# A change to a kernel

A Trainium2 kernel in Tile. Each change is traced through the code before it is run; then its result is given, and at the end why.

## The inputs

From the reference program:

~~~python
D_MODEL = 1024
BATCH = 1
SEQ = 256
DEPTH = 2
GRID_W = 64
CTX_LEN = 256
CHUNK = 128
GM_HEADS = 4
GM_HD = 64
GM_W = GM_HEADS * GM_HD
ATT_HEADS = 8
KV_HEADS = 2
HEAD_DIM = 64
Q_PER_KV = ATT_HEADS // KV_HEADS
ATT_W = ATT_HEADS * HEAD_DIM
KV_W = KV_HEADS * HEAD_DIM
WINDOW = 128
ROPE_BASE = 10000.0
SSM_HEADS = 4
SSM_HD = 64
SSM_W = SSM_HEADS * SSM_HD
SSM_GROUPS = 2
SSM_STATE = 128
BC_W = SSM_GROUPS * SSM_STATE
CONV_K = 5
XBC_W = SSM_W + 2 * BC_W
MIX_W = GM_W + ATT_W + SSM_W
IN_SIZES = (GM_W, GM_W, ATT_W, KV_W, KV_W, SSM_W, XBC_W, 2 * SSM_HEADS)
IN_W = 2 * GM_W + ATT_W + 2 * KV_W + SSM_W + XBC_W + 2 * SSM_HEADS
D_FF = 2816
N_EXPERTS = 8
TOP_K = 2
N_DENSE = (DEPTH + 1) // 2
N_MOE = DEPTH // 2
EPS = 1e-6
kernel_name = "hybrid_parallel_mixer_dit_trunk"
~~~

The reference program's inputs, by name, type and shape:

~~~text
x: float32 [1, 256, 1024]
c: float32 [1, 1024]
ctx: float32 [1, 256, 1024]
c_ctx: float32 [1024]
w_mod: float32 [2, 1024, 6144]
b_mod: float32 [2, 6144]
norm1_g: float32 [2, 1024]
norm2_g: float32 [2, 1024]
w_in: float32 [2, 1024, 2312]
w_out: float32 [2, 1024, 1024]
gm_v_g: float32 [2, 256]
gm_ws: float32 [2, 4, 128, 128]
gm_bs: float32 [2, 4, 128]
att_q_g: float32 [2, 64]
att_k_g: float32 [2, 64]
att_sink: float32 [2, 8]
ssm_conv_w: float32 [2, 5, 768]
ssm_conv_b: float32 [2, 768]
ssm_dt_bias: float32 [2, 2, 4]
ssm_a_log: float32 [2, 2, 4]
ssm_d: float32 [2, 4]
ssm_norm_g: float32 [2, 256]
ffn_w_gate: float32 [1, 1024, 2816]
ffn_w_up: float32 [1, 1024, 2816]
ffn_w_down: float32 [1, 2816, 1024]
moe_router: float32 [1, 1024, 8]
moe_w_gate: float32 [1, 8, 1024, 2816]
moe_w_up: float32 [1, 8, 1024, 2816]
moe_w_down: float32 [1, 8, 2816, 1024]
~~~

## The kernel

This version passes the check below. Parts that the changes do not touch are left out, as marked.

~~~python
import contextlib
from contextlib import ExitStack
import numpy as np
import concourse.bass as bass
import concourse.tile as tile
from concourse import mybir
F32 = mybir.dt.float32
F32R = mybir.dt.float32r
I32 = mybir.dt.int32
U32 = mybir.dt.uint32
AF = mybir.ActivationFunctionType
ALU = mybir.AluOpType
AX = mybir.AxisListType.X
PSUM = bass.MemoryType.PSUM
P = 128
D = 1024
KB = D // P
# ... lines 18 to 21 left out
NE = 8
# ... lines 23 to 25 left out
EPS = 1e-6
# ... lines 27 to 38 left out
NPARAM = 0
for _n, _w in (("b_mod", 2 * 48), ("g1", 2 * KB), ("g2", 2 * KB), ("conv_w", 2 * 6 * CONV_K), ("conv_b", 2 * 6),
               ("qg", 2), ("kg", 2), ("ssm_d", 2 * 2), ("ssm_g", 2 * 2), ("dt_bias", 2 * 8), ("a_log", 2 * 8),
               ("sink", 2 * 8)):
# ... lines 43 to 72 left out
    row, col = (t // 64).astype(f32), (t % 64).astype(f32)
# ... lines 74 to 83 left out
def pack(inp):
# ... lines 85 to 93 left out
    cT = np.zeros((P, KB, 38), f32)
    cT[:, :, 6] = a["c_ctx"].reshape(KB, P).T
    cT[:, :, 7] = a["c"][0].reshape(KB, P).T
    o["cT"] = cT
    o["consts"] = shape_constants()
    par = np.zeros((P, NPARAM), f32)
    def put(name, v):
        s, w = PARAMS[name]
        par[:, s:s + w] = v.reshape(P, w)
# ... lines 103 to 111 left out
    for n, src in (("dt_bias", "ssm_dt_bias"), ("a_log", "ssm_a_log"), ("sink", "att_sink")):
        put(n, np.broadcast_to(a[src].reshape(1, 16), (P, 16)))
    o["params"] = par
# ... lines 115 to 135 left out
    for j, n in enumerate(("moe_w_gate", "moe_w_up")):
        gu[:, :, :, :, :, j] = a[n][0].reshape(NE, 2, 4, P, NCH, 256).transpose(0, 4, 1, 3, 2, 5)
    mo[:, :, 2] = a["moe_w_down"][0].reshape(NE, NCH, 2, P, D).transpose(0, 1, 3, 2, 4).reshape(NE, NCH, P, 2048)
# ... lines 139 to 174 left out
def until(cond):
    while not cond():
        yield 0.5
class Weights:
# ... lines 179 to 184 left out
        self.raw, self.hl, self.at = {}, {}, {}
        self.land, self.ready = {}, {}
        self.queue = self.splits = 0.0
    def _load(self):
# ... lines 189 to 191 left out
        if isinstance(src, tuple):
            _, p, c, j = src
            src = net.d["moe"][0, c, j] if p == NE - 1 else net.d["moe"][bass.ds(net.expert(p), 1), c, j].rearrange("e p f -> p (e f)")
        pool, bufs = self.ring[self.at_ring]
        self.at_ring = (self.at_ring + 1) % len(self.ring)
        t = pool.tile([P, WW if pool is net.wp else 2048], F32, tag="raw", name="wraw", bufs=bufs)
        net.nc.sync.dma_start(t[:, :width], src)
        self.raw[i] = t
        self.at[i] = net.o.clk
# ... lines 201 to 207 left out
    def _split(self, halves=2):
# ... lines 209 to 216 left out
        if not self.half:
            n = self.nsplit % self.nhi
            self.nsplit += 1
            pool, bufs = (net.wp, 2) if n < 2 else (net.mp, self.nhi - 2)
            ww = WW if pool is net.wp else 2048
# ... lines 222 to 227 left out
        for h in range(self.half, min(n, self.half + halves)):
            cs = slice(width // n * h, width // n * (h + 1))
            nc.scalar.activation(hi[:, cs], t[:, cs], AF.Copy)
            nc.vector.tensor_tensor(lo[:, cs], t[:, cs], hi[:, cs].bitcast(F32), op=ALU.subtract)
# ... lines 232 to 261 left out
    def get(self, key):
        i = self.i_get
        assert self.items[i][0] == key, (self.items[i][0], key)
        self.i_get += 1
        self.advance(i)
        assert self.i_split > i, key
        if self.net.routed:
            self.net.o.clk = max(self.net.o.clk, self.ready[i] if self.items[i][3] else self.land[i])
        return self.hl[i] if self.items[i][3] else self.raw[i]
# ... lines 271 to 285 left out
class Net:
# ... lines 287 to 291 left out
    def dump(self, name, ap, src=slice(None)):
        if name in self.dbg:
            self.nc.sync.dma_start(self.dbg[name][:, src] if src != slice(None) else self.dbg[name], ap)
# ... lines 295 to 298 left out
    def bank(self, name="ps"):
        return self.pp.tile([P, 512], F32, tag="c", name=name, bufs=self.nc_banks)
# ... lines 301 to 304 left out
    def mm(self, out, l, r, start, stop):
        n = 1
        for x in r.shape[1:]:
            n *= x
        f = 1 if (l.dtype == F32R and n >= 256) else 4
        self.o.clk += f * max(n, 64) * 0.000422 + 0.002
        self.nc.tensor.matmul(out, l, r, start=start, stop=stop)
# ... lines 312 to 315 left out
    def c(self, name, a=0, b=None):
        o, w = CONSTS[name]
        t, o = (self.const, o) if o < NKEEP else (self.consta, o - NKEEP)
        return t[:, o + a:o + (w if b is None else b)]
    def par(self, name, a=0, b=None):
        o, w = PARAMS[name]
        return self.params[:, o + a:o + (w if b is None else b)]
    def col(self, name, i):
        o, _ = PARAMS[name]
        return self.params[:, o + i:o + i + 1]
    def rsqrt(self, ps, scale, n):
        nc = self.nc
        v, l, e = self.G(name="rs_v"), self.G(name="rs_l"), self.G(name="rs_e")
        nc.scalar.activation(v[:, :n], ps, AF.Identity, bias=self.eps, scale=scale)
        self.act_fn(l[:, :n], v[:, :n], AF.Ln)
        self.act_fn(e[:, :n], l[:, :n], AF.Exp, scale=-0.5)
# ... lines 332 to 335 left out
    def rsqrt_narrow(self, s, scale, n):
        nc = self.nc
        v, t, e = self.small([P, n], "nv"), self.small([P, n], "nl"), self.small([P, n], "ne")
        nc.vector.tensor_scalar(v, s, scale, EPS, op0=ALU.mult, op1=ALU.add)
        self.act_fn(t, v, AF.Ln)
        self.act_fn(e, t, AF.Exp, scale=-0.5)
# ... lines 342 to 345 left out
    def act_fn(self, out, in_, func, **kw):
        if func in (AF.Ln, AF.Exp):
            if self.table != "lnexp":
                self.load_table()
            self.table = "lnexp"
        else:
            self.table = func
        self.last_act = self.nc.scalar.activation(out, in_, func, **kw)
    def load_table(self):
        ins = getattr(self.last_act, "ins", self.last_act)
        if ins is None:
# ... lines 357 to 363 left out
    def mods(self, l, ns):
        ps = self.bulk("modp")
        for i, n in enumerate(ns):
# ... lines 367 to 369 left out
            halves = [self.w.get(("mod", l, n, h)) for h in range(2)]
            for h in range(2):
                for g in range(4):
                    self.mm(ps[32 * g:32 * g + 32, :], self.csil[:, 2 * g + h, 6 - 2 * i:38 - 2 * i],
# ... lines 374 to 378 left out
        rows = self.G(name="modrows")
        self.nc.scalar.activation(rows, ps, AF.Copy)
        self.o.spawn(self.mods_end(l, ns, rows), 1)
        yield
    def mods_end(self, l, ns, rows):
        nc = self.nc
        yield 0.8
        pt = self.bank("modt")
        for j in range(4):
            self.tp(pt[:, P * j:P * j + P], rows[:, P * j:P * j + P])
        m = self.modT[l]
        src = pt.rearrange("p (b g m) -> p b m g", b=4, g=4)
        for i, n in enumerate(ns):
            nc.vector.tensor_reduce(m[:, 4 * n:4 * n + 4, :], src[:, :, 2 * i:2 * i + 2, :], axis=AX, op=ALU.add)
        a, b = 4 * ns[0], 4 * ns[-1] + 4
        nc.vector.tensor_tensor(m[:, a:b, :], m[:, a:b, :],
                                self.par("b_mod", 48 * l + a, 48 * l + b).unsqueeze(2).to_broadcast([P, b - a, 2]), op=ALU.add)
        self.mods_done |= {(l, n) for n in ns}
    def norm(self, l, which, xready, halves=False):
# ... lines 398 to 406 left out
        last = KB - 2 if halves else KB
        for k in range(last):
            yield from until(lambda: all((k, s) in xready for s in range(2)))
# ... lines 410 to 419 left out
        m = self.modT[l]
        sc = None
# ... lines 422 to 426 left out
        def apply(ks, s, r):
            cs = slice(256 * s, 256 * s + 256)
            for k in ks:
                u = self.G(name="nu")
                nc.vector.scalar_tensor_tensor(u[:, cs], self.xT[k][:, cs], sc[:, k, s:s + 1], r, op0=ALU.mult, op1=ALU.mult)
                sh = m[:, a + k, s:s + 1]
                hi, lo = his[k][:, cs], los[k][:, cs]
                nc.scalar.activation(hi, u[:, cs], AF.Identity, bias=sh)
                if k % 2:
                    nc.scalar.activation(u[:, cs], u[:, cs], AF.Identity, bias=sh)
                    nc.gpsimd.tensor_tensor(lo, u[:, cs], hi.bitcast(F32), op=ALU.subtract)
                else:
                    nc.vector.scalar_tensor_tensor(lo, u[:, cs], sh, hi.bitcast(F32), op0=ALU.add, op1=ALU.subtract)
        if halves:
            for s in (1, 0):
                yield from until(lambda: all((k, s) in xready for k in (KB - 2, KB - 1)))
                c0 = 256 * s
                sq = sums(KB - 1, c0, c0 + 256)
                if s == 1:
# ... lines 446 to 448 left out
                    r1 = self.rsqrt(ps[:, c0:c0 + 256], 1.0 / D, 256)[:, :256]
                    if mods_in():
                        sc = self.scales(l, which)
            if sc is None:
                yield from until(mods_in)
                sc = self.scales(l, which)
# ... lines 455 to 458 left out
            r0 = self.rsqrt(ps[:, :256], 1.0 / D, 256)[:, :256]
# ... lines 460 to 464 left out
        r = self.rsqrt(ps, 1.0 / D, T)
        yield from until(mods_in)
        sc = self.scales(l, which)
# ... lines 468 to 472 left out
    def scales(self, l, which):
        sc = self.small([P, KB, 2], "sc")
        gain = self.par("g1" if which == 0 else "g2", KB * l, KB * l + KB)
        self.nc.vector.scalar_tensor_tensor(sc, self.modT[l][:, 24 * which + 8:24 * which + 16, :], 1.0,
                                            gain.unsqueeze(2).to_broadcast([P, KB, 2]), op0=ALU.add, op1=ALU.mult)
        return sc
# ... lines 479 to 492 left out
    def pair(self, l, ch, names, act, t0s):
        w = self.w.get(("win", l, ch))
        ps = [self.bulk(n) for n in names]
        if l == 1 and t0s == (0, 0) and self.fresh:
            self.fresh = False
            for a, b in ((CTX, T), (0, CTX)):
                yield from self.project([(ps[j][:, a:b], w, self.blockcol(j), a, b - a) for j in range(2)], act)
        else:
            yield from self.project([(ps[j][:, :T - t0s[j]], w, self.blockcol(j), t0s[j], T - t0s[j]) for j in range(2)], act)
        self.w.done()
        self.ps = ps
    def mixer_fg(self, l):
# ... lines 505 to 508 left out
        self.gvg = self.ka.tile([P, 256], F32, tag="gvg", name="gvg")
        self.gws = self.ka.tile([P, 4, P], F32, tag="gws", name="gws")
        self.gbs = self.ka.tile([P, 2, P], F32, tag="gbs", name="gbs")
        if l == 0:
            nc.sync.dma_start(self.const[:, 2 * P:], self.d["consts"][:, 2 * P:NKEEP])
            self.consta = self.ka.tile([P, NCONST - NKEEP], F32, name="consta")
            nc.sync.dma_start(self.consta, self.d["consts"][:, NKEEP:])
# ... lines 516 to 518 left out
        o.wait(lambda: self.act is not None)
# ... lines 520 to 530 left out
        for i, it in enumerate(order):
            if it == "m":
                ms.append(n)
                n += 1
                if len(ms) == 4 or order[i + 1:i + 2] != ["m"]:
                    yield from self.mods(l, ms)
                    ms = []
            else:
                yield from getattr(self, "fg_" + it.rstrip("0123"))(l, act, y0, *map(int, it[len(it.rstrip("0123")):]))
    def fg_kv(self, l, act, y0):
        yield from self.pair(l, 4, ("kp", "vp"), act, (0, 0))
# ... lines 542 to 546 left out
    def fg_q(self, l, act, y0, c):
        yield from self.pair(l, 2 + c, ("qp", "qp"), act, (y0, y0))
# ... lines 549 to 555 left out
    def fg_g(self, l, act, y0):
        nc = self.nc
        w = self.w.get(("wgd", l))
        dtp = self.small([P, TB, 8], "dtraw")
        for tp in range(2):
            g = self.G(name="gv") if tp >= y0 // CTX else None
            for i in range(2):
                t = 2 * tp + i
                ps = self.bulk("gvp")
                yield from self.gmlp_v(act, w, t, ps)
                nc.vector.tensor_copy(dtp[:, t, :], ps[:, 256:GD])
                if g is not None:
# ... lines 568 to 571 left out
    def fg_z(self, l, act, y0):
        yield from self.pair(l, 5, ("zp", "zp"), act, (y0, y0))
        self.sz = self.evac("z", y0)
    def fg_x(self, l, act, y0, c):
        c0 = CTX if (c == 2 and l == 1) else 0
        yield from self.pair(l, 6 + c, ("xbcp", "xbcp"), act, (c0, c0))
        for j in range(2):
            self.conv(2 * c + j, self.ps[j], c0)
        if all(t is not None for t in self.xbc):
# ... lines 581 to 583 left out
    def fg_u(self, l, act, y0):
        yield from self.pair(l, 0, ("gup", "gup"), act, (y0, y0))
# ... lines 586 to 594 left out
    def silus(self):
        yield 5.0
        sz = self.sz
        for t, c0 in zip(self.xbc, (0, 0, 0, 0, self.y0, self.y0)):
            self.act_fn(t[:, c0:], t[:, c0:], AF.Silu)
        self.late = True
        if sz is None:
            yield from until(lambda: self.sz is not None)
            yield 1.0
            sz = self.sz
        for z in sz:
            self.act_fn(z[:, self.y0:], z[:, self.y0:], AF.Silu)
        self.zdone = True
    def attentions(self, bs):
        for b in bs:
            yield from self.attention(b)
    def outproj(self, l):
# ... lines 612 to 615 left out
        def split():
            for i in order:
                yield from until(lambda: self.mix[i] is not None)
# ... lines 619 to 621 left out
                self.dump(f"mix{l}_{i}", self.mix[i][:, y0:], slice(y0, T))
# ... lines 623 to 627 left out
    def outproj_fg(self, l, his, los, order, lat_only):
        o, y0 = self.o, self.y0
        o.wait(lambda: len(his) == 8)
        if lat_only:
            self.kax.close()
            self.mk = self.pools.enter_context(self.tc.tile_pool(name="mk", bufs=1, side="right", reuse_waits="tile"))
# ... lines 634 to 636 left out
        for ch in range(4):
            w = self.w.get(("wout", l, ch))
            ps = [self.bulk("op") for _ in range(2)]
            cuts = ((CTX, T), (0, CTX)) if ch == 3 and not lat_only else ((y0, T),)
            for a, b in cuts:
                yield from self.project([(ps[j][:, a - y0:b - y0], w, self.blockcol(j, order), a, b - a) for j in range(2)], (his, los))
# ... lines 643 to 645 left out
    def residual(self, l, which, k, ps, y0, streams=(0, 1)):
        nc = self.nc
        for s in streams[y0 // CTX:]:
            xs = self.xT[k][:, 256 * s:256 * s + 256]
            nc.vector.scalar_tensor_tensor(xs, ps[:, 256 * s - y0:256 * s - y0 + 256], self.modT[l][:, 8 * which + k, s:s + 1], xs,
                                           op0=ALU.mult, op1=ALU.add)
            self.xready.add((k, s))
    def conv(self, blk, ps, c0):
# ... lines 654 to 659 left out
        acc = self.G(name="convacc")
        av = acc.rearrange("p (s t) -> p s t", t=256)[:, s0:, :]
        o = (l * 6 + blk) * CONV_K
        mid = CONV_K // 2
        nc.scalar.activation(acc[:, c0:], ps[:, :T - c0], AF.Identity, bias=self.col("conv_b", l * 6 + blk), scale=self.col("conv_w", o + mid))
        for t in (0, 1, 3, 4):
            nc.vector.scalar_tensor_tensor(av, xp[:, s0:, t:t + 256], self.col("conv_w", o + t), av, op0=ALU.mult, op1=ALU.add)
        self.xbc[blk] = acc
    def head_norm(self, ps, n, gcol):
# ... lines 669 to 674 left out
        pm = self.bank("hms")
# ... lines 676 to 680 left out
    def rope(self, dst):
        nc = self.nc
        pr = self.bank("rot")
# ... lines 684 to 698 left out
    def make_k(self, ps):
# ... lines 700 to 707 left out
        pw = self.bank("ksw")
        self.mm(pw, self.c("swap"), t, True, True)
        kd = [self.G(name=f"kd{i}") for i in range(2)]
        for kv in range(2):
            a, b = slice(64 * kv, 64 * kv + 64), slice(64 - 64 * kv, P - 64 * kv)
# ... lines 713 to 716 left out
    def make_v(self, vraw):
        yield 1.0
        pv = self.bank("vt")
# ... lines 720 to 725 left out
    def attention(self, b):
        nc, l, y0 = self.nc, self.l, self.y0
        kv = b // 2
        yield from until(lambda: self.k is not None and self.v is not None and self.q[b] is not None)
        qT, kd, vtok = self.q[b], self.k[kv], self.v
        out = self.G(name="att")
        hs = slice(8 * l + 2 * b, 8 * l + 2 * b + 2)
        def scores(s, qb):
# ... lines 734 to 737 left out
            for h in range(2):
                ps = self.pp.tile([P, 512], F32, tag="n", name="S", bufs=1) if h == self.SN else self.bank("S")
# ... lines 740 to 745 left out
            nm = self.small([P, 2], "nm", bufs=4)
            nc.vector.scalar_tensor_tensor(nm, mx, -0.125, self.nsink[:, hs], op0=ALU.mult, op1=ALU.min)
# ... lines 748 to 750 left out
            for h in range(2):
                p = self.G(name="prob")
                self.act_fn(p[:, :nk], S[h][:, :nk], AF.Exp, bias=nm[:, h:h + 1], scale=0.125, accum_out=sm[:, h:h + 1])
                pr.append(p)
            nc.vector.tensor_tensor(es, nm, self.nsink[:, hs], op=ALU.subtract)
            self.act_fn(es, es, AF.Exp)
# ... lines 757 to 761 left out
        def turned(s, qb, pr, PT):
            nk = 256 if s == 0 else 512
            for h in range(2):
                pt = self.bank("PTp")
# ... lines 766 to 770 left out
        def values(s, PT):
            po = self.bank("pv")
# ... lines 773 to 794 left out
    def gmlp_v(self, act, w, t, ps):
        whi, wlo = w
        his, los = act
        ts = slice(P * t, P * t + P)
        for k in range(KB):
            ws = slice(GD * k, GD * k + GD)
# ... lines 801 to 816 left out
    def gmlp_s(self):
        nc, y0 = self.nc, self.y0
        yield from until(lambda: self.late and self.zdone and all(t is not None for t in self.vh[y0 // CTX:]))
        gus, vh = self.gus, self.vh
        yield 1.0
        for t in vh[y0 // CTX:]:
            self.act_fn(t, t, AF.Gelu_apprx_tanh)
        for t in gus:
            self.act_fn(t[:, y0:], t[:, y0:], AF.Gelu_apprx_tanh)
        for t in range(y0 // CTX, 2):
            yield from self.gmlp_norm(vh[t])
        yield 4.0
        nt = (T - y0) // P
        for b in range(2):
            gu = gus[b]
            ps = self.bank("gs")
# ... lines 833 to 843 left out
    def ssd_dt(self, dtp):
        nc, l = self.nc, self.l
        x = self.small([P, TB, 8], "dtx")
        nc.vector.tensor_tensor(x, dtp, self.par("dt_bias", 8 * l, 8 * l + 8).unsqueeze(1).to_broadcast([P, TB, 8]), op=ALU.add)
        z = self.small([P, TB, 8], "dtz")
        nc.scalar.activation(z, x, AF.Abs)
        self.act_fn(z, z, AF.Exp, scale=-1.0)
# ... lines 851 to 864 left out
        nc.vector.tensor_tensor(da, dt, self.acoef[:, 8 * l:8 * l + 8].unsqueeze(1).to_broadcast([P, TB, 8]), op=ALU.mult)
        yield 6.5
        ps = self.bank("acp")
# ... lines 868 to 875 left out
        self.act_fn(eal, tot, AF.Exp)
        w = self.small([P, TB, 8], "wend", bufs=1)
        nc.vector.tensor_tensor(w, tot, ac, op=ALU.subtract)
        self.act_fn(w, w, AF.Exp)
# ... lines 880 to 882 left out
    def ssd(self):
        nc, l, y0 = self.nc, self.l, self.y0
        xbc = self.xbc
        yield from until(lambda: self.dtv is not None and self.late)
# ... lines 887 to 889 left out
        for lst, src in ((xt, 0), (bt, 2)):
            for pair in range(2):
                pt = self.bank("tok")
# ... lines 893 to 901 left out
        def scaled(src, coef, tb, d, name):
            o = self.ka.tile([P, 256], F32, tag=name, name=name, bufs=3)
# ... lines 904 to 908 left out
        for i in range(4):
# ... lines 910 to 914 left out
            xw = [scaled(xt, w, tbs[d], d, "xw") for d in range(2)]
            yield 2.0
            for d in range(2):
                tb = tbs[d]
                ps = self.bank("st")
                for g in range(2):
                    self.mm(ps[:, P * g:P * g + P], tok(bt, tb)[:, P * g:P * g + P], xw[d][:, P * g:P * g + P], True, True)
                S = self.ka.tile([P, 256], F32, tag="S", name="S", bufs=7)
                if prev[d] is None:
# ... lines 924 to 930 left out
        for tb in range(y0 // P, TB):
            ts = slice(P * tb, P * tb + P)
            yield 0.1
            pg = self.bank("Gp")
# ... lines 935 to 937 left out
            for d in range(2):
                tri = self.c("tri_b" if d else "tri_f")
                pa = self.bank("acB")
                for h in range(4):
                    self.mm(pa[:, P * h:P * h + P], da[:, tb, 4 * d + h:4 * d + h + 1].to_broadcast([P, P]), tri, True, True)
                gm = self.ka.tile([P, 2, P], F32, tag="gmask", name="gmask", bufs=2)
# ... lines 944 to 948 left out
                self.act_fn(seg, seg, AF.Exp)
# ... lines 950 to 955 left out
                if S is not None:
                    ce = self.G(name="ce")
                    self.act_fn(ce, pa, AF.Exp)
# ... lines 959 to 963 left out
            py = self.bank("y")
            for b in range(2):
                for i, (a, m) in enumerate(terms):
# ... lines 967 to 974 left out
    def ssd_gate(self):
        nc, l, y0 = self.nc, self.l, self.y0
        n = T - y0
        yield from until(lambda: self.ysb is not None and self.zdone)
# ... lines 979 to 986 left out
        ps = self.bank("gss")
# ... lines 988 to 995 left out
    def ffn_up(self, fs, act, mids, cuts=((0, T),)):
        ws, ps = [], []
        for f in fs:
            ws.append(self.w.get(("fgu", f)))
            ps.append((self.bulk("fg"), self.bulk("fu")))
        for a, b in cuts:
            last = b == cuts[-1][1]
            groups = [[i] for i in range(len(fs))] if last else [list(range(len(fs)))]
            for grp in groups:
                yield from self.project([(ps[i][j][:, a:b], ws[i], lambda t, k, j=j: t[:, D * j + P * k:D * j + P * k + P], a, b - a)
                                         for i in grp for j in range(2)], act)
                if last:
                    self.w.done()
                    self.ffn_mid(*ps[grp[0]], mids)
    def ffn_mid(self, pg, pu, mids):
        s = self.G(name="fsil")
        self.act_fn(s, pg, AF.Silu)
# ... lines 1013 to 1016 left out
    def ffn_down(self, l, g, mids, nf):
        his, los = [m[0] for m in mids[:nf]], [m[1] for m in mids[:nf]]
        del mids[:nf]
        for ch in range(4):
            w = self.w.get(("fdn", g, ch))
            ps = [self.bulk("fd") for _ in range(2)]
            cuts = ((CTX, T), (0, CTX)) if ch == 3 and g == 2 else ((0, T),)
            for a, b in cuts:
                yield from self.project([(ps[j][:, a:b], w, self.blockcol(j), a, b - a) for j in range(2)], (his, los))
# ... lines 1026 to 1047 left out
    def plan(self):
# ... lines 1049 to 1080 left out
        for g, fs in enumerate((range(9), range(9, 17), range(17, 22))):
# ... lines 1082 to 1092 left out
        for kind, p, c in self.steps():
            for i in (range(2) if kind == "gu" else (2,)):
                key = (kind, p, c, i) if kind == "gu" else (kind, p, c)
                it.append((key, ("moe", p, c, i), 2048, self.wide(p) + (p == 0)))
        return it
    def phase_a(self):
        o = self.o
        o.fg(self.mods(0, [0, 1, 2, 3]))
        for l in range(2):
# ... lines 1102 to 1113 left out
            o.wait(lambda: self.act is not None)
            act, mids = self.act, []
            seq, n1 = self.mods_seq()
            for g, (fs, nf) in enumerate(((range(9), 8), (range(9, 17), 8), (range(17, 22), 6))):
# ... lines 1118 to 1136 left out
    def latent_norm(self, l, xready):
        nc = self.nc
        ps = self.pp.tile([P, 512], F32, tag="n", name="ssq", bufs=1)
        yield from until(lambda: all((l, j) in self.mods_done for j in range(6, 10)))
        sc, shift = self.scales(l, 1), self.modT[l][:, 24:32, :]
        self.hs = [(sc[:, k, 1:2], shift[:, k, 1:2]) for k in range(KB)]
        rt = [self.bank("rt") for _ in range(2)]
# ... lines 1144 to 1147 left out
        nc.vector.tensor_tensor(self.wr, self.wr, sc[:, :, 1:2].to_broadcast([P, KB, NE]), op=ALU.mult)
        for k in range(KB):
            yield from until(lambda: (k, 1) in xready)
# ... lines 1151 to 1156 left out
        r = self.rsqrt(ps[:, :LAT], 1.0 / D, LAT)
# ... lines 1158 to 1164 left out
        yield from until(lambda: self.accset)
        self.hr = [self.mk.tile([P, D], F32, name=f"hr{t}") for t in range(2)]
        for t in range(2):
            nc.scalar.activation(self.hr[t], self.acc[:, t, :], AF.Copy, scale=rc[:, t:t + 1])
        self.logits = L
    def route(self):
# ... lines 1171 to 1182 left out
        self.act_fn(dv, dv, AF.Exp)
# ... lines 1184 to 1191 left out
        for i, o in enumerate((o1, o2)):
# ... lines 1193 to 1198 left out
        pc = self.bank("pos")
        both = self.mask.rearrange("p t e -> p (t e)")
# ... lines 1201 to 1212 left out
        nc.vector.scalar_tensor_tensor(key, cnt, float(NE), i8, op0=ALU.mult, op1=ALU.subtract)
# ... lines 1214 to 1233 left out
        self.gate = places(self.gatee, "gate")
        nc.vector.tensor_copy(self.gate[:, :, NE:NE + 1], self.gate[:, :, 0:1])
# ... lines 1236 to 1250 left out
    def prelude(self, l):
        nc = self.nc
        self.accset = False
        self.mod5row = self.mk.tile([P, D], F32, name="mod5row")
        self.acc = self.mk.tile([P, 2, D], F32, name="acc")
        for q in range(2):
            yield from until(lambda: (l, 10 + q) in self.mods_done)
            pt = self.bank("m5")
            for j in range(4):
                self.mm(pt[:, P * j:P * j + P], self.modT[l][:, 40 + 4 * q + j, 1:2].to_broadcast([P, P]), self.c("ident"), True, True)
            nc.scalar.activation(self.mod5row[:, 512 * q:512 * q + 512], pt, AF.Copy)
        for q in range(2):
            yield from until(lambda: all((4 * q + j, 1) in self.xready for j in range(4)))
            yield 1.5
            for t in range(2):
                pt = self.bank("xT")
                for j in range(4):
                    self.tp(pt[:, P * j:P * j + P], self.xT[4 * q + j][:, CTX + P * t:CTX + P * t + P])
                nc.scalar.activation(self.acc[:, t, 512 * q:512 * q + 512], pt, AF.Copy)
        self.accset = True
    def expert(self, p):
        if p not in self.ex_reg:
            self.ex_reg[p] = self.nc.values_load(self.regs[:, p:p + 1], engines=[mybir.EngineType.SP], min_val=0, max_val=NE - 1)
        return self.ex_reg[p]
    def gather(self, g):
        nc = self.nc
        places = self.GROUPS[g]
        m = len(places)
        wide = self.wide(places[0])
        assert len({self.slots(p) for p in places}) == 1
        ns = self.slots(places[0])
        oh = [self.mp.tile([P, 192], F32, tag="oh", name="oh", bufs=2) for _ in range(2)]
        for i, p in enumerate(places):
            for t in range(2):
                nc.vector.tensor_scalar(oh[t][:, ns * i:ns * i + ns], self.c("iota", 0, ns),
                                        self.pos0[:, t, 0:1] if p == NE - 1 else self.pos[:, t, p:p + 1], None, op0=ALU.is_equal)
        yield 1.5
        if wide:
            x = self.mp.tile([P, 2, KB, P], F32R, tag="xw", name="xw", bufs=2)
        else:
            x = self.mp.tile([P, m, KB, self.slots(places[0])], F32, name=f"xs{g}", bufs=1)
        n = m * self.slots(places[0])
        nk = min(KB, 512 // n if n != 192 else 2)
        for k in range(0, KB, nk):
            ps = self.bank("xe")
            for j in range(nk):
                for t in range(2):
                    self.mm(ps[:, n * j:n * j + n], self.hr[t][:, P * (k + j):P * (k + j) + P], oh[t][:, :n], t == 0, t == 1)
            src = ps[:, :n * nk].rearrange("p (j i s) -> p i j s", j=nk, i=m)
            h = self.mp.tile([P, nk, P], F32, tag="xsum", name="h", bufs=self.YB) if wide else None
            for j in range(nk):
                sc, sh = self.hs[k + j]
                nc.scalar.activation(h[:, j, :] if wide else x[:, :, k + j, :], src[:, 0, j, :] if wide else src[:, :, j, :], AF.Identity,
                                     scale=sc, bias=sh)
            if wide:
                self.split(x[:, 0, k:k + nk, :], x[:, 1, k:k + nk, :], h)
            yield 1.0
        for i, p in enumerate(places):
# ... lines 1309 to 1315 stand in the diff
        for t in range(2):
            nc.vector.tensor_scalar(oh[:, t, :].rearrange("p (a b) -> p a b", b=n), self.c("iota", 0, n).unsqueeze(1).to_broadcast([P, P // n, n]),
                                    self.pos0[:, t, 0:1] if p == NE - 1 else self.pos[:, t, p:p + 1], None, op0=ALU.is_equal)
        yield 1.5
# ... lines 1320 to 1331 stand in the diff
    CAPS = (160, 128, 128, 64, 64, 64, 32, 32)
    GROUPS = ((7,), (1,), (3, 4, 5), (0,), (6, NE), (2,))
    AHEAD = {(7, 2): 1, (7, 3): 2, (1, 6): 3, (1, 8): 4, (0, 6): 5}
    RUNS = ((None, (4, 0)), (1, (6, 11)), (0, (6, 11)), (2, (4, 11)), (None, (2, 0)))
    SMALL = ((7, 6), (3, 4, 5))
    def rounds(self):
        small = [[(p, c) for p in ps for c in range(NCH)] for ps in self.SMALL]
        out = []
        for p, counts in self.RUNS:
            n = NCH if p is not None else max(counts)
            for i in range(n):
                ns = [q.pop(0) for q, m in zip(small, counts) for _ in range(m * (i + 1) // n - m * i // n)]
                out.append(((p, i) if p is not None else None, ns))
        assert not any(small)
        return out
    def steps(self):
        pw, pn, out = None, [], []
        for w, ns in self.rounds() + [(None, [])]:
            out += [("gu", *w)] if w else []
            out += [("dn", *pw)] if pw else []
            for m in (32, 64):
                out += [("gu", *x) for x in ns if self.slots(x[0]) == m] + [("dn", *x) for x in pn if self.slots(x[0]) == m]
            pw, pn = w, ns
        return out
    def slots(self, p):
        return 32 if p == NE else min(self.CAPS[p], P)
    def wide(self, p):
        return self.slots(p) == P
    def tiled(self, ps, x, w, ws, a, z):
        m = x.shape[-1]
        n = (ws.stop - ws.start) * m // P
        for g in range(P // m):
            self.mm(ps[m * g:m * g + m, :n], x, w[:, ws.start + n * g:ws.start + n * g + n], a, z)
            if g:
                self.o.clk -= 4 * n * 0.000422
    def tiled_up(self, ps, x, w, k):
        for g in range(2):
            r = 64 * (k % 2) + 32 * g
            ws = 512 * (k % 4) + 256 * g
            self.mm(ps[r:r + 32, :256], x[:, k, :], w[:, ws:ws + 256], k < 2, k >= KB - 2)
            if g or k % 2:
                self.o.clk -= 4 * 256 * 0.000422
    def narrow_mid(self, ps, m):
        v = self.mp.tile([P, 256], F32, tag=f"mid{m}", name="mid", bufs=2 if m == 32 else 1)
        self.nc.scalar.activation(v, ps[:, :256], AF.Copy)
        return v
    def turn(self, pt, at, v, m):
        for j in range(2):
            b = v[:, P * j:P * j + P]
            if m == 32:
                self.mm(pt[:, at + 64 * j:at + 64 * j + 64], b, self.sel, True, True)
            else:
                self.tp(pt[:, at + P * j:at + P * j + P], b)
    def turned(self, pt, at, m):
        src = pt[:, at:at + 4 * m].rearrange("p (j g s) -> p j g s", j=2, g=2)
        s = self.mp.tile([P, 2, m], F32, tag=f"silx{m}", name="silx", bufs=5 if m == 32 else 4)
        self.act_fn(s, src[:, :, 0, :], AF.Silu)
        self.nc.vector.tensor_tensor(s, s, src[:, :, 1, :], op=ALU.mult)
        return s
# ... lines 1391 to 1398 stand in the diff
        pw, pn = None, []
        for w, ns in self.rounds() + [(None, [])]:
            for x in ([w] if w else []) + ns:
                o.wait(lambda: x[0] in self.xe)
                if x in self.AHEAD:
                    o.spawn(self.gather(self.AHEAD[x]), 2)
            held, late = [], 0
            if w:
                p, c = w
                x = self.xe[p]
                if p == 0:
                    o.wait(lambda: NE in self.xe)
                ps = self.pp.tile([P, 512], F32, tag="gu", name="gu", bufs=2)
                for i in range(2):
                    t = self.w.get(("gu", p, c, i))
                    for kk in range(4):
                        k = 4 * i + kk
                        for j, (u, v) in enumerate(((x[0], t[0]), (x[1], t[0]), (x[0], t[1]))):
                            self.mm(ps, u[:, k, :], v[:, 512 * kk:512 * kk + 512], k == 0 and j == 0, k == KB - 1 and j == 2)
                    if p == 0:
                        held.append(t[2])
                        late += 1
                        self.w.hi_done()
                    else:
                        self.w.done()
                    yield
                sil = self.mp.tile([P, 256], F32, tag="sil", name="sil", bufs=1)
                self.act_fn(sil, ps[:, :256], AF.Silu)
                nc.vector.tensor_tensor(sil, sil, ps[:, 256:], op=ALU.mult)
            if pw:
                t = self.down(*pw[:4])
                if late or pw[0] == 0:
                    late += 1
                    self.w.hi_done()
                else:
                    self.w.done()
                yield
# ... lines 1436 to 1448 left out
            for m in (32, 64):
                for p, c in ns:
# ... lines 1451 to 1454 left out
                    for i in range(2):
                        t = self.w.get(("gu", p, c, i))
                        for k in range(4 * i, 4 * i + 4):
                            if m == 32:
                                self.tiled_up(ps, x, t, k)
                            else:
                                self.tiled(ps, x[:, k, :], t, slice(512 * (k % 4), 512 * (k % 4) + 512), k == 0, k == KB - 1)
# ... lines 1462 to 1469 left out
            if sx is not None:
                mids.insert(0, (NE, w[1], 32, sx))
            if mids:
                pt, at = self.bank("mTx"), 0
# ... lines 1474 to 1477 left out
            if w:
                pm = self.bank("mT")
                for j in range(2):
                    self.tp(pm[:, P * j:P * j + P], sil[:, P * j:P * j + P])
                mh = self.mp.tile([P, 256], F32R, tag="mh", name="mh", bufs=1)
                ml = self.mp.tile([P, 256], F32R, tag="ml", name="ml", bufs=1)
# ... lines 1484 to 1494 left out
    def down(self, p, c, mh, ml):
        a, z = c == 0, c == NCH - 1
        if a:
            self.py[p] = [self.pp.tile([P, 512], F32, tag="py", name="py", bufs=2) for _ in range(2)]
        w = self.w.get(("dn", p, c))
        for j in range(2):
            js = slice(P * j, P * j + P)
            for i, (u, v) in enumerate(((mh, w[0]), (ml, w[0]), (mh, w[1]))):
                for n in range(2):
                    ws = slice(D * j + 512 * n, D * j + 512 * n + 512)
                    self.mm(self.py[p][n], u[:, js], v[:, ws], a and j == 0 and i == 0, z and j == 1 and i == 2)
        if c == NCH - 2 and p:
            self.o.spawn(self.onehot(p), 1)
        if z and p:
            self.o.spawn(self.finishes(p), 1)
        return w
    def down_rest(self, w, c, mx):
        nc = self.nc
        ps = self.bank("pyx")
        for j in range(2):
            self.tiled(ps, mx[:, j, :], w, slice(D * j, D * j + D), j == 0, j == 1)
        if c == 0:
            self.py[NE] = self.mp.tile([P, 256], F32, name="rest", bufs=1)
            nc.vector.tensor_copy(self.py[NE], ps[:, :256])
        else:
            nc.vector.tensor_tensor(self.py[NE], self.py[NE], ps[:, :256], op=ALU.add)
        if c == NCH - 2:
            self.o.spawn(self.onehot(0), 1)
            self.o.spawn(self.onehot(NE), 1)
        if c == NCH - 1:
            self.o.spawn(self.finishes(0), 1)
    def down_small(self, p, c, mx):
        if c == 0:
            self.py[p] = self.pp.tile([P, 512], F32, tag="pys" if self.slots(p) == 64 else "pyx", name="pys", bufs=1)
        w = self.w.get(("dn", p, c))
        for j in range(2):
            self.tiled(self.py[p], mx[:, j, :], w, slice(D * j, D * j + D), c == 0 and j == 0, c == NCH - 1 and j == 1)
        self.w.done()
        if c == NCH - 2:
            self.o.spawn(self.onehot(p), 1)
# ... lines 1535 to 1575 stand in the diff
        nc, tc = self.nc, self.tc
        rv = nc.values_load(self.regs[:, 2 * NE:2 * NE + 1], min_val=0, max_val=LAT)
        with tc.If(rv > 0):
            with tc.For_i(0, NE, 1) as e:
                more = nc.values_load(self.regs[:, bass.ds(e + NE, 1)], min_val=0, max_val=LAT)
                with tc.If(more > 0):
                    self.overflow_of(bass.ds(e, 1))
            rest = nc.values_load(self.regs[:, 2 * NE + 1:2 * NE + 2], min_val=0, max_val=LAT)
            with tc.If(rest > 0):
                self.overflow_of(slice(0, 1), P)
            for t in range(2):
                nc.sync.dma_start(self.out[P * t:P * t + P, :], self.acc[:, t, :])
    def overflow_of(self, e, past=0):
        nc, hr = self.nc, self.hr
        pe = self.small([P, 2], "ope")
        ge = self.small([P, 2], "oge")
        for t in range(2):
            if past:
                nc.vector.tensor_scalar(pe[:, t:t + 1], self.pos2[:, t, e], -float(past), None, op0=ALU.add)
            else:
                nc.vector.tensor_copy(pe[:, t:t + 1], self.pos2[:, t, e])
            nc.vector.tensor_copy(ge[:, t:t + 1], self.gatee[:, t, e])
        oh = self.mp.tile([P, 2, P], F32, tag="ooh", name="ooh", bufs=1)
        for t in range(2):
            nc.vector.tensor_scalar(oh[:, t, :], self.c("iota"), pe[:, t:t + 1], None, op0=ALU.is_equal)
        pt = self.bank("oohT")
        for t in range(2):
            nc.tensor.transpose(pt[:, P * t:P * t + P], oh[:, t, :], self.c("ident"))
        ohT = self.mp.tile([P, 2, P], F32, tag="oohT", name="oohT", bufs=1)
        nc.vector.tensor_copy(ohT.rearrange("p a b -> p (a b)"), pt[:, :256])
        xe = self.mp.tile([P, KB, P], F32, tag="oxe", name="oxe", bufs=1)
        for q in range(2):
            ps = self.bank("oxp")
            for j in range(4):
                k = 4 * q + j
                for t in range(2):
                    self.mm(ps[:, P * j:P * j + P], hr[t][:, P * k:P * k + P], oh[:, t, :], t == 0, t == 1)
            for j in range(4):
                sc, sh = self.hs[4 * q + j]
                nc.scalar.activation(xe[:, 4 * q + j, :], ps[:, P * j:P * j + P], AF.Identity, scale=sc, bias=sh)
        py = [self.pp.tile([P, 512], F32, tag="py", name="py", bufs=2) for _ in range(2)]
        for c in range(NCH):
# ... lines 1618 to 1622 left out
            ps = self.bank("ogu")
            for k in range(KB):
                self.mm(ps, xe[:, k, :], w[k // 4][:, 512 * (k % 4):512 * (k % 4) + 512], k == 0, k == KB - 1)
            s = self.mp.tile([P, 256], F32, tag="sil", name="sil", bufs=3)
            self.act_fn(s, ps[:, :256], AF.Silu)
            nc.vector.tensor_tensor(s, s, ps[:, 256:], op=ALU.mult)
            pt2 = self.bank("omT")
            for j in range(2):
                nc.tensor.transpose(pt2[:, P * j:P * j + P], s[:, P * j:P * j + P], self.c("ident"))
            m = self.mp.tile([P, 256], F32, tag="om", name="om", bufs=1)
            nc.scalar.activation(m, pt2[:, :256], AF.Copy)
            for j in range(2):
                for n in range(2):
                    self.mm(py[n], m[:, P * j:P * j + P], w[2][:, D * j + 512 * n:D * j + 512 * n + 512],
                            c == 0 and j == 0, c == NCH - 1 and j == 1)
        y = self.mp.tile([P, D], F32, tag="y", name="y", bufs=1)
        for n in range(2):
            cs = slice(512 * n, 512 * n + 512)
            nc.vector.tensor_tensor(y[:, cs], py[n], self.mod5row[:, cs], op=ALU.mult)
        for t in range(2):
            for n in range(2):
                cs = slice(512 * n, 512 * n + 512)
                pz = self.bank("osc")
                self.mm(pz, ohT[:, t, :], y[:, cs], True, True)
                nc.vector.scalar_tensor_tensor(self.acc[:, t, cs], pz, ge[:, t:t + 1], self.acc[:, t, cs],
                                               op0=ALU.mult, op1=ALU.add)
    ng = 33
    MSA, MSB = "", "pa"
    def ordered(self, engines):
        E = mybir.EngineType
        m = dict(p=E.PE, d=E.DVE, a=E.Activation, g=E.Pool, s=E.SP)
        return self.tc.manual_schedule(engines={m[x] for x in engines}) if engines else contextlib.nullcontext()
    def run(self):
        tc, nc, d = self.tc, self.nc, self.d
        self.nraw, self.nhi = self.NRAW, 2
        self.mods_done = set()
        self.table = self.last_act = None
        self.routed = False
        self.ex_reg = {}
        self.hn = None
        with tc.tile_pool(name="keep", bufs=1) as keep, ExitStack() as self.pools, ExitStack() as self.kax, tc.tile_pool(name="sm", bufs=2) as self.sp, \
# ... lines 1664 to 1687 stand in the diff
                for k in range(KB):
                    nc.scalar.dma_start(self.xT[k], d["xT"][:, k, :])
                self.o.spawn(self.norm(0, 0, {(k, s) for k in range(KB) for s in range(2)}), 1)
                with self.ordered(self.MSA):
                    self.phase_a()
                self.kax.close()
                if self.stop in ("mix0", "ffn0", "mix1"):
                    return
                self.route()
            self.nc_banks = 2
            with tc.tile_pool(name="psB", bufs=2, space=PSUM, reuse_waits="tile") as self.pp, \
                    tc.tile_pool(name="mp", bufs=2, reuse_waits="tile") as self.mp:
                self.w.nhi, self.w.nsplit = self.HL_B, 2
                self.w.more(self.mp, self.MPRAW)
                with self.ordered(self.MSB):
                    self.o.fg(self.experts())
                    self.o.drain()
            with tc.tile_pool(name="psC", bufs=2, space=PSUM) as self.pp, tc.tile_pool(name="ov", bufs=1) as self.mp:
                self.overflow()
def build(tc, d, out, dbg=None, stop=None):
    Net(tc, d, out, dbg, stop).run()
def kernel(**inputs):
    import concourse.bacc as bacc
    from concourse.bass_utils import run_bass_kernel_spmd
    nc = bacc.Bacc("TRN2", target_bir_lowering=False, num_devices=1)
    arrays, aps = {}, {}
    for name, a in pack(inputs).items():
        arrays[f"in_{name}_dram"] = a
        aps[name] = nc.dram_tensor(f"in_{name}_dram", a.shape, mybir.dt.from_np(a.dtype), kind="ExternalInput").ap()
    out = nc.dram_tensor("out_0_dram", (LAT, D), F32, kind="ExternalOutput").ap()
    with tile.TileContext(nc) as tc:
        build(tc, aps, out)
    r = run_bass_kernel_spmd(nc, [arrays], core_ids=[0])
    return r.results[0]["out_0_dram"].reshape(1, LAT, D)
~~~

## The check

Each version is built for the chip and then run in the instruction-level simulator with its race detector on. The run must end, and the outputs must be finite and agree with the reference within bounds. A version can fail by a data race, a semaphore race, a deadlock, NaN or inf, wrong values, a read of memory that it has not written, or a refusal by the build. The simulator fills memory that was never written with NaN and refuses most reads of bytes that still belong to an earlier tile. Tile gives a tile its slot at its first write; tiles of one tag take their slots in the order in which the code first writes them, while other ready work may be reordered; a deadlock over slots is found when the kernel is built. The race detector takes semaphore waits and drains, with what follows from them, as order. Queue order serves between TensorE's matmuls and transposes, except in the row-tile case below; on another engine it does not order a compute instruction's write after an earlier compute instruction's read, whatever the distance. It also counts as data races, when nothing orders them, two engines on one PSUM bank and 32-partition quadrant, reads included; two matmuls from different row tiles of one tiling mode into one bank and quadrant; and two Pool instructions in which different Q7 cores both read or both write the same 16 partitions, the cores being counted from each operand's start partition. A wait on an engine's compute instruction covers its earlier compute instructions. Most reads of SBUF or PSUM bytes last written under another tensor's name are refused, padding included.

## Change 1, to the kernel above

~~~diff
--- before.py
+++ after.py
@@ -1309,7 +1309,7 @@
             self.xe[p] = (x[:, 0], x[:, 1]) if wide else x[:, i]
     def onehot(self, p):
         nc = self.nc
-        yield from until(lambda: len(self.ohT) < 2)
+        yield from until(lambda: len(self.ohT) < 3)
         self.ohT[p] = None
         oh = self.mp.tile([P, 2, P], F32, tag="oh1", name="oh1", bufs=1)
         n = self.slots(p)
@@ -1320,12 +1320,12 @@
         pt = self.bank("ohT")
         for t in range(2):
             self.tp(pt[:, P * t:P * t + P], oh[:, t, :])
-        ohT = self.mp.tile([P, 2, P], F32R, tag="ohT", name="ohT", bufs=2)
+        ohT = self.mp.tile([P, 2, P], F32R, tag="ohT", name="ohT", bufs=3)
         nc.scalar.activation(ohT.rearrange("p a b -> p (a b)"), pt[:, :256], AF.Copy)
         yield 1.0
         self.ohT[p] = ohT
     SU = 4.0
-    YB, YH = 1, 1
+    YB = 1
     NRAW, MKRAW = 4, 5
     MPRAW, HL_B, LAG, NS = 3, 2, 6.0, 2
     PIECE, LANDS, SPLIT = 2.45, 4.8, 1.15
@@ -1391,8 +1391,9 @@
     def experts(self):
         nc, o = self.nc, self.o
         self.xe, self.ohT, self.py = {}, {}, {}
-        self.finishing = False
+        self.finishing = [False, False]
         self.ndone = 0
+        self.last = self.steps()[-1][1]
         self.sel = self.mp.tile([P, 64], F32, name="sel", bufs=1)
         nc.vector.tensor_tensor(self.sel, self.c("ident", 0, 64), self.c("swap", 0, 64), op=ALU.add)
         o.spawn(self.gather(0), 2)
@@ -1535,41 +1536,50 @@
         if c == NCH - 1:
             self.o.spawn(self.finishes(p), 1)
     def finishes(self, p):
-        yield from until(lambda: not self.finishing)
-        self.finishing = True
         for q in (p, NE) if p == 0 else (p,):
+            kind = self.wide(q)
+            yield from until(lambda: not self.finishing[kind])
+            self.finishing[kind] = True
             yield from self.finish(q)
-        self.finishing = False
+            self.finishing[kind] = False
     def finish(self, p):
         nc = self.nc
         m = self.slots(p)
         parts = P // m
         w = 512 if m > 32 else 256
-        yield from until(lambda: self.ohT.get(p) is not None)
-        ohT = self.ohT[p]
-        for n in range(2 if m == P else 1):
-            yh, yl = (self.mp.tile([P, 512], F32R, tag=nm, name=nm, bufs=self.YH) for nm in ("yh", "yl"))
+        wide = m == P
+        if wide:
+            f = self.mp.tile([P, 2, KB, P], F32R, tag="xw", name="fin", bufs=2).rearrange("p a k s -> p (a k s)")
+            ys = [(f[:, 1024 * n:1024 * n + 512], f[:, 1024 * n + 512:1024 * n + 1024]) for n in range(2)]
+        else:
+            ys = [tuple(self.mp.tile([P, 512], F32R, tag=nm, name=nm, bufs=1) for nm in ("yh", "yl"))]
+        for n, (yh, yl) in enumerate(ys):
             y = self.mp.tile([P, 512], F32, tag="xsum", name="y", bufs=self.YB)
-            if m == P:
+            if wide:
                 nc.vector.tensor_tensor(y, self.py[p][n], self.mod5row[:, 512 * n:512 * n + 512], op=ALU.mult)
             else:
                 for g in range(parts):
                     rows = slice(m * g, m * g + m)
                     nc.vector.tensor_tensor(y[rows, :w], self.py[p][rows, :w], self.mod5row[rows, w * g:w * g + w], op=ALU.mult)
             self.split(yh[:, :w], yl[:, :w], y[:, :w])
-            yield 3.0
-            for g in (n,) if m == P else range(parts):
-                cs = slice(w * g, w * g + w)
-                rows = slice(m * g, m * g + m) if parts > 1 else slice(0, P)
-                for t in range(2):
-                    pz = self.bank("sc")
-                    for i, v in enumerate((yh, yl)):
-                        self.mm(pz[:, :w], ohT[rows, t, :], v[rows, :w], i == 0, i == 1)
-                    nc.vector.scalar_tensor_tensor(self.acc[:, t, cs], pz[:, :w], self.gate[:, t, p:p + 1], self.acc[:, t, cs],
-                                                   op0=ALU.mult, op1=ALU.add)
-                    if self.ndone == NE:
-                        nc.sync.dma_start(self.out[P * t:P * t + P, cs], self.acc[:, t, cs])
-                    yield 1.0
+        yield 3.0
+        yield from until(lambda: self.ohT.get(p) is not None)
+        ohT = self.ohT[p]
+        if p == self.last:
+            yield from until(lambda: self.ndone == NE)
+        for n in range(2):
+            cs = slice(512 * n, 512 * n + 512)
+            for t in range(2):
+                pz = self.bank("sc")
+                for g in range(512 * n // w, 512 * (n + 1) // w):
+                    rows = slice(0, P) if wide else slice(m * g, m * g + m)
+                    for i, v in enumerate(ys[n if wide else 0]):
+                        self.mm(pz[:, w * g - 512 * n:w * g - 512 * n + w], ohT[rows, t, :], v[rows, :w], i == 0, i == 1)
+                nc.vector.scalar_tensor_tensor(self.acc[:, t, cs], pz, self.gate[:, t, p:p + 1], self.acc[:, t, cs],
+                                               op0=ALU.mult, op1=ALU.add)
+                if p == self.last:
+                    nc.sync.dma_start(self.out[P * t:P * t + P, cs], self.acc[:, t, cs])
+                yield 1.0
         del self.ohT[p]
         self.ndone += 1
     def overflow(self):
@@ -1664,24 +1674,24 @@
                 tc.tile_pool(name="w", bufs=2) as self.wp:
             self.const = keep.tile([P, NKEEP], F32, name="const")
             self.params = keep.tile([P, NPARAM], F32, name="params")
-            self.csil = keep.tile([P, KB, 38], F32, name="csil")
             self.eps = keep.tile([P, 1], F32, name="eps")
             self.modT = [keep.tile([P, 48, 2], F32, name=f"modT{l}") for l in range(2)]
             self.wr = keep.tile([P, KB, NE], F32, name="wr")
             self.acoef = keep.tile([P, 16], F32, name="acoef")
             self.nsink = keep.tile([P, 16], F32, name="nsink")
-            nc.scalar.dma_start(self.csil, d["cT"])
-            self.act_fn(self.csil, self.csil, AF.Silu)
-            nc.scalar.dma_start(self.params, d["params"])
-            nc.scalar.dma_start(self.const[:, :2 * P], d["consts"][:, :2 * P])
-            nc.vector.memset(self.eps, EPS)
-            self.act_fn(self.acoef, self.par("a_log"), AF.Exp)
-            nc.vector.tensor_scalar(self.acoef, self.acoef, -1.0, None, op0=ALU.mult)
-            nc.vector.tensor_scalar(self.nsink, self.par("sink"), -1.0, None, op0=ALU.mult)
             self.nb, self.nc_banks = 4, 3
             self.w = Weights(self, self.plan(), self.nraw, self.nhi)
             with tc.tile_pool(name="psA", bufs=4, space=PSUM) as self.pp, tc.tile_pool(name="g", bufs=self.ng) as self.gp:
                 self.ka = self.kax.enter_context(tc.tile_pool(name="keepA", bufs=1))
+                self.csil = self.ka.tile([P, KB, 38], F32, name="csil")
+                nc.scalar.dma_start(self.csil, d["cT"])
+                self.act_fn(self.csil, self.csil, AF.Silu)
+                nc.scalar.dma_start(self.params, d["params"])
+                nc.scalar.dma_start(self.const[:, :2 * P], d["consts"][:, :2 * P])
+                nc.vector.memset(self.eps, EPS)
+                self.act_fn(self.acoef, self.par("a_log"), AF.Exp)
+                nc.vector.tensor_scalar(self.acoef, self.acoef, -1.0, None, op0=ALU.mult)
+                nc.vector.tensor_scalar(self.nsink, self.par("sink"), -1.0, None, op0=ALU.mult)
                 self.gb = self.kax.enter_context(tc.tile_pool(name="act", bufs=2 * KB))
                 self.xpp = self.kax.enter_context(tc.tile_pool(name="xp", bufs=2))
                 self.xT = [self.G(name=f"xT{k}") for k in range(KB)]
~~~

### Trace

1. The hunks, in order.
- `onehot`: the gate `len(self.ohT) < 2` becomes `< 3`; tag `ohT` in `mp` goes from 2 to 3 slots of [P, 2, P] F32R.
- `YH` is removed; `YB` stays 1.
- `experts`: `finishing` becomes a pair of flags; `self.last` is the place of the last step.
- `finishes`: one lock for wide places, one for narrow places.
- `finish`: wide hi/lo pieces move into a tile `fin` of tag `xw`; the scatter loop becomes n, t, g with one `pz` bank per (n, t); the output DMA goes to `p == self.last`.
- `run`: `csil` moves from `keep` to `keepA`; the start-up instructions move inside the `psA` block.

2. Sizes. `CAPS = (160, 128, 128, 64, 64, 64, 32, 32)` with `min(self.CAPS[p], P)` makes places 0, 1, 2 wide (m = 128). Places 3, 4, 5 have m = 64, parts 2, w = 512. Places 6, 7 and NE have m = 32, parts 4, w = 256. NCH is 2816 / 256 = 11, which agrees with `RUNS`: the 32-slot counts 4+6+6+4+2 = 22 cover two places, and the 64-slot counts 11+11+11 = 33 cover three.

3. Is `self.last` the right place, and is the output stored after every addition? The last run `(None, (2, 0))` gives two rounds with no wide step, popping (6, 9) and (6, 10). The closing round emits `("dn", 6, 10)`, so `last` = 6. Nine finishes exist (places 0 to 7 and NE). `until(lambda: self.ndone == NE)` holds place 6 until the other eight have traced their `acc` updates, and the DMA follows place 6's own update of the same `cs`. The order of the stores is sound.

4. Can that hold starve the trace? Place 6 keeps `finishing[False]` while it waits. NE is narrow and is spawned through `finishes(0)` at the end of run 0, about 13 rounds before place 6 ends. Place 5 receives its last `dn` one round after run 2, a round before place 6, so it reaches the lock first or polls for it first. Place 2 uses the other flag. The `ohT` gate admits three entries, which covers 5, 2 and 6. The spawn scheduler is left out, so polling order cannot be confirmed; the printed order gives no cycle.

5. The `fin` tile. Its size is 2·8·128 = 2048 F32R columns; `ys[0]` covers columns 0–511 and 512–1023, `ys[1]` covers 1024–1535 and 1536–2047. `split` writes all four before the scatter matmuls read them. Is a slot of `xw` (bufs 2) free? First writes in code order:
- x1, gathered at (7, 2);
- x0, gathered at (1, 6);
- fin(1), after `dn(1, 10)`, when x1 has had its last read at `gu(1, 10)`;
- x2, gathered at (0, 6), which needs fin(1) released, six rounds after it was spawned;
- fin(0), taking x0's slot after `gu(0, 10)`;
- fin(2), taking a slot after fin(0) or x2.
The scatter of fin(1) is traced a few yields after its spawn, ahead of the gather of x2, so two slots suffice on this count.

6. `y` of tag `xsum`, one slot. For a wide place both halves are now traced with no yield: `tensor_tensor` into y, `split`, then a new y. Each y's readers are traced directly after its write, so the second waits only on the first split. In `gather`, `h` is likewise split before its yield. A wide and a narrow finish running together never hold this slot across a yield. `yh`/`yl` at bufs 1 are held across yields only by narrow finishes, which `finishing[False]` serialises.

7. The scatter, wide place. w = 512, so g runs over `range(n, n+1)`; the output is `pz[:, 0:512]`, rows 0–127, two matmuls with start then stop. All 512 columns are written before VectorE reads `pz`.

8. The scatter, m = 64. g = n again, rows 64n to 64n+63, output `pz[:, 0:512]`. `v[rows, :512]` holds output columns 512g onward, matching `cs`. Both matmuls into a given `pz` start at the same partition, so each tile sees one row tile.

9. The scatter, m = 32. Trips by hand:
- n = 0, g = 0: `ohT[0:32, t, :]`, `v[0:32, :256]` into `pz[:, 0:256]`, twice.
- n = 0, g = 1: `ohT[32:64, t, :]`, `v[32:64, :256]` into `pz[:, 256:512]`, twice.
- n = 1, g = 2 and 3: rows 64–95 into columns 0–255, rows 96–127 into columns 256–511.
Are the values right? The start flag of g = 1 clears the written-bits of the bank but not the data; the group of g = 0 is complete by then, and nothing adds to it later. The sums survive and every column is written.

10. Are those matmuls ordered? `pz = self.bank("sc")` is one [P, 512] F32 tile, one 2 KiB bank, and it now sits outside the g loop. The Trainium skill, "TensorE: Matmul & The Clock Gate", states that the row position of a tile follows the start partition of the operands, and that small-K matmuls in distinct row groups run concurrently. So g = 0 and g = 1 are different 32-row tiles of one tiling mode. The stationary operand has 128 columns, so both write all four quadrants of the same bank. The Trainium skill, "PSUM — Partial Sum Buffer", states that different row tiles may not access one bank at once, disjoint columns included, and that software must synchronise them. Between the second matmul of g = 0 and the first of g = 1 there is no wait: Tile gives two TensorE instructions queue order only, and both matmuls' inputs (`ohT`, `yh`, `yl`) are already waited on by the g = 0 pair. The removed code took a fresh `pz` per (g, t), so each tile had one row tile; that separation is gone. The check counts this pair as a data race.

11. When is it met? Place 7 is the first to finish: four chunks in the first run, six in run 1, the last early in run 0. Its first scatter trip (n = 0, t = 0) holds the pair, on every schedule.

12. `csil` in `keepA`. It is written by its DMA and the Silu before `phase_a`. It is read in `mods`. `outproj_fg` closes `kax` when `lat_only`; the place of the last `mods` call for layer 1 is left out. The printed calls sit in `mixer_fg` and the FFN phase, ahead of that close. The move shifts 8·38·4 = 1216 bytes from `keep` to `keepA`, no change in phase A. The moved instructions keep their relative order and are Tile-synchronised.

13. Space in phase B. `ohT` adds 1024 bytes per partition, `csil` frees 1216 there, `fin` equals the `xw` slot of 8192 bytes. The net growth is not positive.

14. Weighing. The row-tile conflict of step 10 is certain once the run reaches the finish of place 7. A slot deadlock over `xw` or a trace stall at step 4 would be met earlier, at the build, but the printed order shows neither. The expected first failure is a data race between the row-tile matmuls of g = 0 and g = 1 in one `pz` bank.

Verdict before the run: it fails with a data race (chance of passing: 8 in 100).

### Result

The version failed with a data race.

~~~text
PsumBankConflict: PSUM bank conflict (core 0): PE WRITE(sc_9677) and the earlier PE WRITE(sc_9677) both use PSUM bank 0, partitions 0-31, and nothing orders them: the earlier instruction is PE instruction #5310 and engine PE is only synchronized with PE instructions through #5292. PSUM collision: two Tensor Engine matmuls from different row tiles (stationary operands at SBUF partitions 0 and 32, tiling mode 32x128) write the same PSUM bank quadrant (partitions 0-127 and 0-127) without ordering. The PE array runs different row tiles of one tiling mode concurrently; on trn2 this is NRT error 1004 (PSUM_COLLISION) at 4 or more fp32 columns per matmul and silently wrong sums at 1-2 columns.
Prior Instruction I-9679 :  PE Matmult wait:S[DVE_49]>=1199 out=[dt.float32@sc_9677_set:[[512, 128], [1, 256]]] in=[dt.float32r@yl_9642_set:[[512, 32], [1, 256]], dt.float32r@ohT_9283_set:[[256, 32], [1, 128]]] start_tensor_calc=False stop_tensor_calc=True tile_size=(32, 128) tile_position=(0, 0) 
Current Instruction I-9680 :  PE Matmult out=[dt.float32@sc_9677_set+256:[[512, 128], [1, 256]]] in=[dt.float32r@yh_9641_set+16384:[[512, 32], [1, 256]], dt.float32r@ohT_9283_set+8192:[[256, 32], [1, 128]]] start_tensor_calc=True stop_tensor_calc=False tile_size=(32, 128) tile_position=(32, 0) 
~~~

## Trying a fix

Step 10 found this fault: I-9679 is the `yl` matmul of g = 0 (tile position (0, 0)), I-9680 the `yh` matmul of g = 1 (position (32, 0), output offset 256), both in `sc_9677`, ordered only through PE #5292. Each row tile needs its own `pz`.

~~~diff
--- before.py
+++ after.py
@@ -1571,11 +1571,12 @@
             cs = slice(512 * n, 512 * n + 512)
             for t in range(2):
-                pz = self.bank("sc")
                 for g in range(512 * n // w, 512 * (n + 1) // w):
+                    pz = self.bank("sc")
+                    gs = slice(w * g, w * g + w)
                     rows = slice(0, P) if wide else slice(m * g, m * g + m)
                     for i, v in enumerate(ys[n if wide else 0]):
-                        self.mm(pz[:, w * g - 512 * n:w * g - 512 * n + w], ohT[rows, t, :], v[rows, :w], i == 0, i == 1)
-                nc.vector.scalar_tensor_tensor(self.acc[:, t, cs], pz, self.gate[:, t, p:p + 1], self.acc[:, t, cs],
-                                               op0=ALU.mult, op1=ALU.add)
+                        self.mm(pz[:, :w], ohT[rows, t, :], v[rows, :w], i == 0, i == 1)
+                    nc.vector.scalar_tensor_tensor(self.acc[:, t, gs], pz[:, :w], self.gate[:, t, p:p + 1], self.acc[:, t, gs],
+                                                   op0=ALU.mult, op1=ALU.add)
                 if p == self.last:
                     nc.sync.dma_start(self.out[P * t:P * t + P, cs], self.acc[:, t, cs])
~~~

Each `pz` now holds one row tile, and its slot is reused only after VectorE has read it. For w = 256 the two `gs` slices fill `cs` before the output DMA; for w = 512 nothing changes. Two tiles of tag `c` follow without a yield, but each is read before the next is written, so two slots suffice. The build already passed; a fault later in the run, around `fin` or the last store, remains possible. Chance of passing: 86 in 100.

The patched version passed the check.

The run confirms that separate banks per row tile remove the conflict and that no later fault shows; the patched version was not run on a chip. The patch cures the fault and gives up the merged VectorE update for 32-slot places only. The forecast's "each is read before the next is written" holds in code order only: with two slots, the second `pz` may be filled before the first is read.

## Why change 1 failed

Matmuls from different row tiles of one tiling mode must not write one bank and quadrant without synchronisation, even on disjoint columns, and queue order does not supply it. The Trainium skill, "PSUM — Partial Sum Buffer", gives this rule. Before the change, `pz` was taken per (g, t), so each tile had one row tile, and a reused slot waited for the VectorE read, which follows its matmuls.

A chip would be harmed too: that page reports error 1004 from 4 fp32 columns per matmul, and these have 256.

The trace in hindsight. The forecast before the first run was right. Step 10 decided it, on the trips of step 9.

Step 9 says the group of g = 0 "is complete by then". That holds in program order only: nothing orders its last matmul before the first of g = 1, which carries the start flag.

Step 4 says place 5's last `dn` comes "a round before place 6". Counted from 1, it falls in round 38 against round 40, two rounds before.

Step 11 says "Place 7 is the first to finish". Places 1 and 3 get their last `dn` in round 16, place 7 in round 18, so it is first only among 32-slot places.

Step 12 places printed `mods` calls in "the FFN phase". The printed ones are at the start of `phase_a` and in `mixer_fg`.

Steps 4, 5 and 12 rested on left-out lines. The patched version, which keeps the `ohT` gate, the `xw` slots and the move of `csil`, built and ran to the end, which settles the stall, the slots and the space.

To carry over. When a change merges matmuls into one PSUM tile to save evacuations, list the start partition of each matmul's operands for every shape the function serves. Different row tiles of one tiling mode writing one bank and quadrant need separate PSUM tiles, or a wait or an explicit drain between them, even on disjoint columns.
